# Attention stage: P-tile buffer depth, a plan that carries the logits lookahead across query blocks, and the matching vector-engine issue order

A Trainium2 kernel in raw Bass, reviewed for correctness before it was run.

## The reference

~~~python
import math
import jax, jax.numpy as jnp
from jax import lax
import numpy as np
D_MODEL = 1024
BATCH = 1
SEQ = 2048
DEPTH = 1
HEAD_DIM = 64
A_HEADS = 8
B_HEADS = 8
B_KV_HEADS = 2
IDX_HEADS = 4
IDX_DIM = 64
TOPK_MAX = 256
WINDOW = 128
BLOCK = 128
N_BUCKETS = 32
MAX_DISTANCE = 128
D_FF = 3072
CONV_W = 3
LN_EPS = 1e-5
ALPHA = (2 * DEPTH) ** 0.25
BETA = (8 * DEPTH) ** -0.25
A_Q = A_HEADS * HEAD_DIM
A_KV = HEAD_DIM
IDX_Q = IDX_HEADS * IDX_DIM
IDX_K = IDX_DIM
IDX_W = IDX_HEADS
B_Q = B_HEADS * HEAD_DIM
B_KV = B_KV_HEADS * HEAD_DIM
GATE = 2 * D_MODEL
IN_SIZES = (A_Q, A_KV, A_KV, IDX_Q, IDX_K, IDX_W, B_Q, B_KV, B_KV, GATE)
IN_VALUE_SLOTS = (2, 8)
D_IN = sum(IN_SIZES)
SPLIT_POINTS = tuple(int(c) for c in np.cumsum(IN_SIZES)[:-1])
kernel_name = "hybrid_dsa_swa_sink_gated_deepnorm"
def layer_norm(x, g, b):
    xf = x.astype(jnp.float32)
    mu = jnp.mean(xf, axis=-1, keepdims=True)
    var = jnp.mean(jnp.square(xf - mu), axis=-1, keepdims=True)
    return ((xf - mu) * lax.rsqrt(var + LN_EPS)).astype(x.dtype) * g + b
def t5_bucket(dist):
    max_exact = N_BUCKETS // 2
    d = jnp.maximum(dist, 0)
    df = jnp.maximum(d, 1).astype(jnp.float32)
    large = max_exact + (jnp.log(df / max_exact) / math.log(MAX_DISTANCE / max_exact)
                         * (N_BUCKETS - max_exact)).astype(jnp.int32)
    large = jnp.minimum(large, N_BUCKETS - 1)
    return jnp.where(d < max_exact, d, large)
def sparse_attention(q, k, v, qi, ki, wi, bias_a):
    bsz, s_len = q.shape[0], q.shape[1]
    topk = min(TOPK_MAX, s_len // 4)
    n_blk = s_len // BLOCK
    key_pos = jnp.arange(s_len, dtype=jnp.int32)
    scale = HEAD_DIM ** -0.5
    gather = jax.vmap(lambda t, idx: t[idx])
    def block(n):
        start = n * BLOCK
        qb = lax.dynamic_slice_in_dim(q, start, BLOCK, axis=1)
        qib = lax.dynamic_slice_in_dim(qi, start, BLOCK, axis=1)
        wib = lax.dynamic_slice_in_dim(wi, start, BLOCK, axis=1)
        q_pos = start + jnp.arange(BLOCK, dtype=jnp.int32)
        dots = jnp.einsum('bqhd,bkd->bqhk', qib, ki, preferred_element_type=jnp.float32)
        score = jnp.einsum('bqh,bqhk->bqk', wib.astype(jnp.float32), jax.nn.relu(dots))
        causal = key_pos[None, :] <= q_pos[:, None]
        score = jnp.where(causal[None], score, -jnp.inf)
        _, sel = lax.top_k(score, topk)
        valid = sel <= q_pos[None, :, None]
        kg = gather(k, sel)
        vg = gather(v, sel)
        logits = jnp.einsum('bqhd,bqkd->bhqk', qb, kg,
                            preferred_element_type=jnp.float32) * scale
        bias = bias_a[t5_bucket(q_pos[None, :, None] - sel)]
        logits = logits + jnp.transpose(bias, (0, 3, 1, 2)).astype(jnp.float32)
        logits = jnp.where(valid[:, None], logits, -jnp.inf)
        p = jax.nn.softmax(logits, axis=-1)
        return jnp.einsum('bhqk,bqkd->bqhd', p.astype(v.dtype), vg)
    out = lax.map(block, jnp.arange(n_blk, dtype=jnp.int32))
    return jnp.transpose(out, (1, 0, 2, 3, 4)).reshape(bsz, s_len, A_HEADS * HEAD_DIM)
def sliding_window_attention(q, k, v, sinks, bias_b):
    bsz, s_len = q.shape[0], q.shape[1]
    n_blk = s_len // BLOCK
    grp = B_HEADS // B_KV_HEADS
    scale = HEAD_DIM ** -0.5
    qb = q.reshape(bsz, n_blk, BLOCK, B_KV_HEADS, grp, HEAD_DIM)
    def band(t):
        tp = jnp.pad(t, ((0, 0), (BLOCK, 0), (0, 0), (0, 0)))
        tb = tp.reshape(bsz, n_blk + 1, BLOCK, B_KV_HEADS, HEAD_DIM)
        return jnp.concatenate([tb[:, :-1], tb[:, 1:]], axis=2)
    kb, vb = band(k), band(v)
    logits = jnp.einsum('bnqhgd,bnkhd->bnhgqk', qb, kb,
                        preferred_element_type=jnp.float32) * scale
    i = jnp.arange(BLOCK, dtype=jnp.int32)[:, None]
    j = jnp.arange(2 * BLOCK, dtype=jnp.int32)[None, :]
    dist = i + BLOCK - j
    bias = bias_b[t5_bucket(dist)]
    bias = jnp.transpose(bias, (2, 0, 1)).reshape(B_KV_HEADS, grp, BLOCK, 2 * BLOCK)
    key_pos = jnp.arange(n_blk, dtype=jnp.int32)[:, None, None] * BLOCK - BLOCK + j[None]
    mask = (dist >= 0)[None] & (dist < WINDOW)[None] & (key_pos >= 0)
    logits = jnp.where(mask[None, :, None, None], logits + bias.astype(jnp.float32), -jnp.inf)
    sink = sinks.astype(jnp.float32).reshape(B_KV_HEADS, grp)[None, None, :, :, None, None]
    m = jnp.maximum(jnp.max(logits, axis=-1, keepdims=True), sink)
    e = jnp.exp(logits - m)
    p = e / (jnp.sum(e, axis=-1, keepdims=True) + jnp.exp(sink - m))
    o = jnp.einsum('bnhgqk,bnkhd->bnqhgd', p.astype(v.dtype), vb)
    return o.reshape(bsz, s_len, B_HEADS * HEAD_DIM)
def token_mixer(x, w_in, w_pa, w_pb, w_o, sinks, rel_bias):
    bsz, s_len, _ = x.shape
    z = x @ w_in
    qa, ka, va, qi, ki, wi, qb, kb, vb, gate = jnp.split(z, SPLIT_POINTS, axis=-1)
    wi = wi * (IDX_HEADS ** -0.5 * IDX_DIM ** -0.5)
    ya = sparse_attention(qa.reshape(bsz, s_len, A_HEADS, HEAD_DIM), ka, va,
                          qi.reshape(bsz, s_len, IDX_HEADS, IDX_DIM), ki, wi,
                          rel_bias[:, :A_HEADS])
    yb = sliding_window_attention(qb.reshape(bsz, s_len, B_HEADS, HEAD_DIM),
                                  kb.reshape(bsz, s_len, B_KV_HEADS, HEAD_DIM),
                                  vb.reshape(bsz, s_len, B_KV_HEADS, HEAD_DIM),
                                  sinks, rel_bias[:, A_HEADS:])
    g = jax.nn.sigmoid(gate)
    merged = g[..., :D_MODEL] * (ya @ w_pa) + g[..., D_MODEL:] * (yb @ w_pb)
    return merged @ w_o
def conv_ffn(x, w_up, conv_w, conv_b, w_down):
    s_len = x.shape[1]
    u = x @ w_up
    up = jnp.pad(u, ((0, 0), (CONV_W - 1, 0), (0, 0)))
    c = conv_b + sum(up[:, j:j + s_len] * conv_w[j] for j in range(CONV_W))
    gte, val = c[..., :D_FF], c[..., D_FF:]
    return (jax.nn.gelu(gte) * val) @ w_down
def setup_inputs(seed: int = 0) -> dict:
    key = jax.random.key(seed)
    ks = jax.random.split(key, 16)
    f32 = jnp.float32
    nrm = lambda k, shape, s: jax.random.normal(k, shape, f32) * s
    col_scale = jnp.concatenate([
        jnp.full((n,), BETA if idx in IN_VALUE_SLOTS else 1.0, f32)
        for idx, n in enumerate(IN_SIZES)])
    return {
        "x": nrm(ks[0], (BATCH, SEQ, D_MODEL), 1.0),
        "w_in": nrm(ks[1], (DEPTH, D_MODEL, D_IN), D_MODEL ** -0.5) * col_scale,
        "w_pa": nrm(ks[2], (DEPTH, A_Q, D_MODEL), A_Q ** -0.5 * BETA),
        "w_pb": nrm(ks[3], (DEPTH, B_Q, D_MODEL), B_Q ** -0.5 * BETA),
        "w_o": nrm(ks[4], (DEPTH, D_MODEL, D_MODEL), D_MODEL ** -0.5 * BETA),
        "attn_sinks": nrm(ks[5], (DEPTH, B_HEADS), 0.5),
        "rel_bias": nrm(ks[6], (N_BUCKETS, A_HEADS + B_HEADS), 0.5),
        "ln1_g": 1.0 + nrm(ks[7], (DEPTH, D_MODEL), 0.02),
        "ln1_b": nrm(ks[8], (DEPTH, D_MODEL), 0.02),
        "w_up": nrm(ks[9], (DEPTH, D_MODEL, 2 * D_FF), D_MODEL ** -0.5 * BETA),
        "conv_w": nrm(ks[10], (DEPTH, CONV_W, 2 * D_FF), CONV_W ** -0.5),
        "conv_b": nrm(ks[11], (DEPTH, 2 * D_FF), 0.02),
        "w_down": nrm(ks[12], (DEPTH, D_FF, D_MODEL), D_FF ** -0.5 * BETA),
        "ln2_g": 1.0 + nrm(ks[13], (DEPTH, D_MODEL), 0.02),
        "ln2_b": nrm(ks[14], (DEPTH, D_MODEL), 0.02),
    }
def reference(x, w_in, w_pa, w_pb, w_o, attn_sinks, rel_bias, ln1_g, ln1_b,
              w_up, conv_w, conv_b, w_down, ln2_g, ln2_b):
    for l in range(DEPTH):
        mix = token_mixer(x, w_in[l], w_pa[l], w_pb[l], w_o[l], attn_sinks[l], rel_bias)
        x = layer_norm(ALPHA * x + mix, ln1_g[l], ln1_b[l])
        ffn = conv_ffn(x, w_up[l], conv_w[l], conv_b[l], w_down[l])
        x = layer_norm(ALPHA * x + ffn, ln2_g[l], ln2_b[l])
    return x
_drawn_inputs = setup_inputs
def setup_inputs(seed=0):
    import zlib
    import numpy as np
    out = dict(_drawn_inputs(seed))
    spreads = {}
    factors = {'w_pa': 4.281,
     'w_pb': 3.557,
     'w_o': 2.741,
     'attn_sinks': 29.528,
     'rel_bias': 7.048,
     'ln1_g': 7.754,
     'ln1_b': 8.184,
     'conv_b': 8.0,
     'ln2_g': 7.512,
     'ln2_b': 7.876}
    for name, (base, spread) in spreads.items():
        noise = np.random.default_rng([zlib.crc32(name.encode()), seed]).standard_normal(out[name].shape)
        drawn = base * np.exp(spread * noise) if base else spread * noise
        out[name] = __import__('jax').numpy.asarray(drawn.astype(out[name].dtype))
    for name, factor in factors.items():
        out[name] = (out[name] * factor).astype(out[name].dtype)
    return out
~~~

## The kernel before

This version passed the check below.

Parts that the change does not touch are left out, as marked.

~~~python
from contextlib import ExitStack
import concourse.bass as bass
from concourse import mybir
ALU = mybir.AluOpType
ACT = mybir.ActivationFunctionType
AX = mybir.AxisListType
F32 = mybir.dt.float32
F32R = mybir.dt.float32r
BF16 = mybir.dt.bfloat16
I32 = mybir.dt.int32
P = 128
SEQ, DM, DH = 2048, 1024, 64
NB = SEQ // P
KT = DM // P
HEADS = 8
QW = HEADS * P
IDX_HEADS, TOPK, WINDOW = 4, 256, 128
NBUCKET, MAXDIST = 32, 128
DFF = 3072
FT = DFF // P
ALPHA = 2.0 ** 0.25
EPS = 1e-5
SCALE = DH ** -0.5
C_QA, C_KA, C_QI, C_KI, C_WI, C_QB, C_KB, C_VB, C_G = 0, 512, 640, 896, 960, 964, 1476, 1604, 1732
D_IN = C_G + 2 * DM
NEG = -1.0e30
LOW = -3.0e38
CH = 512
NCH = SEQ // CH
BAND = 384
class Stage:
# ... lines 32 to 41 left out
    def sb(self, name, shape, dt):
        return self.ctx.enter_context(self.nc.sbuf_tensor(f"{self.name}_{name}", shape, dt))
    def ps(self, name, shape, dt=F32):
        return self.ctx.enter_context(self.nc.psum_tensor(f"{self.name}_{name}", shape, dt))
    def sem(self, name):
        self.sems.append(self.nc.alloc_semaphore(f"{self.name}_{name}"))
# ... lines 48 to 88 left out
def stage_project(nc, x, w_in, zt, xhi, xlo, ident):
    with Stage(nc, "prj") as s:
        RX = 3
# ... lines 92 to 102 left out
        G = 2 * NB
        @block.sync
        def _(sp):
# ... lines 106 to 111 left out
            for t, (c0, w) in enumerate(cols):
                sp.wait_ge(ev, NCH * (t + 1))
                sp.dma_start(zt[c0:c0 + w, :], out[0:w].rearrange("p c f -> p (c f)")).then_inc(st, 16)
            sp.wait_ge(st, 16 * len(cols))
        @block.tensor
        def _(pe):
# ... lines 118 to 139 left out
        def _(act):
            for g in range(G):
                b, half = g // 2, g % 2
                act.wait_ge(tr, g + 1)
                act.activation(xhi[:, 4 * half:4 * half + 4, b * P:(b + 1) * P],
                               acc[:, g % 8, :].rearrange("p (j f) -> p j f", j=4), ACT.Copy).then_inc(hi, 1)
                if g == 8:
                    act.wait_ge(ldw, 16)
                    act.activation(whi[:], wraw[:], ACT.Copy).then_inc(whid, 1)
            for i in range(3 * NCH):
                act.wait_ge(mm, i + 1)
                if i >= NCH and i % NCH == 0:
                    act.wait_ge(st, 16 * (i // NCH))
                w = cols[i // NCH][1]
                act.activation(out[0:w, i % NCH, :], acc[0:w, i % 8, :], ACT.Copy).then_inc(ev, 1)
        @block.vector
        def _(dve):
            for g in range(G):
                b, half = g // 2, g % 2
                dve.wait_ge(hi, g + 1)
                dve.tensor_tensor(xlo[:, 4 * half:4 * half + 4, b * P:(b + 1) * P],
                                  acc[:, g % 8, :].rearrange("p (j f) -> p j f", j=4),
                                  f32(xhi[:, 4 * half:4 * half + 4, b * P:(b + 1) * P]), ALU.subtract).then_inc(lo, 1)
            dve.wait_ge(whid, 1)
            dve.tensor_tensor(wlo[:], wraw[:], f32(whi[:]), ALU.subtract).then_inc(wlod, 1)
def stage_index(nc, zt, score, ident):
    with Stage(nc, "idx") as s:
# ... lines 167 to 180 left out
        FIRST = TOPK // P
        work = [(n, c, min(CH, (n + 1) * P - c * CH)) for n in range(FIRST, NB) for c in range(-(-(n + 1) * P // CH))]
        @block.sync
        def _(sp):
# ... lines 185 to 191 left out
            for i, (n, c, w) in enumerate(work):
                sp.wait_ge(ac, i + 1)
                sp.dma_start(score[n, :, c * CH:c * CH + w], sc[:, i % 2, 0:w]).then_inc(st[i % 2], 16)
            sp.wait_ge(st0, 16 * (-(-len(work) // 2)))
            sp.wait_ge(st1, 16 * (len(work) // 2))
        @block.gpsimd
        def _(pool):
# ... lines 199 to 203 left out
        def _(act):
            for i in range(IDX_HEADS + 1):
                act.wait_ge(ld, 32 * (i + 1))
                act.activation(qst[:, i, :] if i < IDX_HEADS else khh[:], raw[:], ACT.Copy).then_inc(rd, 1)
            for i, (n, c, w) in enumerate(work):
                for h in range(IDX_HEADS):
# ... lines 210 to 214 left out
        def _(dve):
            for i in range(IDX_HEADS):
                dve.wait_ge(rd, i + 1)
                dve.tensor_tensor(qst[DH:P, i, :], raw[DH:P], f32(qst[DH:P, i, :]), ALU.subtract).then_inc(sub, 1)
            dve.wait_ge(rd, IDX_HEADS + 1)
            dve.tensor_tensor(klo[:], raw[0:DH], f32(khh[0:DH]), ALU.subtract).then_inc(sub, 1)
            dve.wait_ge(trs, 1)
            dve.tensor_scalar(wi[:], dots[:, 0, 0:NB * IDX_HEADS].rearrange("p (n h) -> p n h", n=NB),
                              IDX_HEADS ** -0.5 * DH ** -0.5, None, ALU.mult).then_inc(wiv, 1)
            dve.wait_ge(wiv, 1)
            dve.wait_ge(trid, 1)
# ... lines 226 to 249 left out
        def _(pe):
# ... lines 251 to 257 left out
            for i, (n, c, w) in enumerate(work):
                for h in range(IDX_HEADS):
# ... lines 260 to 262 left out
                    pe.matmul(o, qst[:, h, n * P:(n + 1) * P], khh[:, c * CH:c * CH + w], start=True, stop=False)
                    pe.matmul(o, qst[0:DH, h, n * P:(n + 1) * P], klo[:, c * CH:c * CH + w], start=False, stop=True).then_inc(mm, 1)
def stage_select(nc, w_in, zt, score, mask, xhi, xlo):
    with Stage(nc, "sel") as s:
# ... lines 267 to 275 left out
        GM = max(len(g) for g in groups)
        WIDE = max(sum((n + 1) * P for n in g) for g in groups)
# ... lines 278 to 291 left out
        def _(sp):
            for g, blocks in enumerate(groups):
# ... lines 294 to 296 left out
                for i, n in enumerate(blocks):
                    w = (n + 1) * P
                    sp.wait_ge(mkd, n - groups[0][0] + 1)
                    sp.dma_start(mask[n, :, 0:w], msk[:, 0:w]).then_inc(stm, 16)
            sp.wait_ge(stm, 16 * sum(len(g) for g in groups))
        @block.scalar
        def _(act):
# ... lines 304 to 306 left out
            def split(t):
                act.wait_ge(ldw[t % 2], 16 * (t // 2 + 1))
                if t >= 2:
                    act.wait_ge(mm, NCH * (t - 1))
                act.activation(whi[:, t % 2], wraw[:, t % 2], ACT.Copy).then_inc(whid, 1)
            load(0)
            load(1)
            split(0)
            for t in range(len(tiles)):
# ... lines 316 to 320 left out
                for c in range(NCH):
                    act.wait_ge(mm, NCH * t + c + 1)
                    if t and c == 0:
                        act.wait_ge(st, 16 * t)
                    act.activation(out[:, c, :], acc[:, 4 * (t % 2) + c, :], ACT.Copy).then_inc(ev, 1)
                act.wait_ge(ev, NCH * (t + 1))
                act.dma_start(zt[tiles[t]:tiles[t] + P, :], out[:].rearrange("p c f -> p (c f)")).then_inc(st, 16)
            act.wait_ge(st, 16 * len(tiles))
        @block.gpsimd
        def _(pool):
            for t in range(len(tiles)):
                pool.wait_ge(whid, t + 1)
                pool.tensor_tensor(wlo[:, t % 2], wraw[:, t % 2], f32(whi[:, t % 2]), ALU.subtract).then_inc(wlod, 1)
        @block.tensor
        def _(pe):
# ... lines 336 to 345 left out
        def _(dve):
# ... lines 347 to 352 left out
            for g, blocks in enumerate(groups):
# ... lines 354 to 372 left out
                STEPS = m + 5
                with dve.Fori(0, 31) as r:
# ... lines 375 to 385 left out
                    dve.wait_ge(dv, v0 + 2 + m)
                    dve.tensor_scalar(okm[:, 0:m], ok[:, 0:m], -1.0, None, ALU.mult).then_inc(dv, 1)
                    dve.wait_ge(dv, v0 + 3 + m)
                    dve.scalar_tensor_tensor(thr[:, 0:m], okm[:, 0:m], bit[:, 0:1], thr[:, 0:m], ALU.bitwise_and, ALU.bitwise_or).then_inc(dv, 1)
                    dve.wait_ge(dv, v0 + 4 + m)
                    dve.tensor_scalar(bit[:, 0:1], bit[:, 0:1], 1, None, ALU.logical_shift_right).then_inc(dv, 1)
                    dve.wait_ge(dv, v0 + 5 + m)
                n_dv += 31 * STEPS
# ... lines 394 to 409 left out
                        dve.wait_ge(stm, n_st)
                    dve.tensor_scalar(msk[:, 0:w], sel[:, 0:w], -1.0, -NEG, ALU.add, ALU.mult).then_inc(mkd, 1)
                    n_st += 16
def stage_attend(nc, kind, zt, mask, bands, sinks, yt, ident):
    with Stage(nc, f"att{kind}") as s:
        KV = 1 + kind
        AHEAD = 1 + kind
        NQ = AHEAD + 1
        C_Q = C_QB if kind else C_QA
        KROW = [C_KB, C_KB + DH] if kind else [C_KA]
        VROW = C_VB if kind else C_KA
        khh = s.sb("khh", [P, KV, SEQ], F32R)
        klo = s.sb("klo", [P, KV, SEQ], F32R)
        vhi = s.sb("vhi", [P, KV, NB, P], F32R)
        vlo = s.sb("vlo", [P, KV, NB, P], F32R)
        bhi = s.sb("bhi", [P, 2, QW], F32R)
        blo = s.sb("blo", [P, 2, QW], F32R)
        bq = s.sb("bq", [P, HEADS, 2 * P], BF16)
        raw = s.sb("raw", [P, 2, QW], F32)
        qst = s.sb("qst", [P, NQ, QW], F32R)
        q2 = s.sb("q2", [P, NQ, QW], F32R)
        pf = s.sb("pf", [P, 2, QW], F32)
        phi = s.sb("phi", [P, 2, QW], F32R)
        plo = s.sb("plo", [P, 2, QW], F32R)
        msk = s.sb("msk", [P, 2, SEQ], BF16)
        cm = s.sb("cm", [P, 2 * P], BF16)
        cm0 = s.sb("cm0", [P, 2 * P], BF16)
        idb = s.sb("idb", [P, P], BF16)
        idr = s.sb("idr", [P, P], F32R)
        nid = s.sb("nid", [P, P], F32)
        irep = s.sb("irep", [P, CH], BF16)
        ones = s.sb("ones", [P, P], F32R)
        dg = s.sb("dg", [P, QW], F32R)
        aux = s.sb("aux", [P, QW], F32)
        y = s.sb("y", [P, 4, P], F32)
        junk = s.sb("junk", [P, 2, CH], BF16)
        mx = s.sb("mx", [P, HEADS, NCH], F32)
        mm8 = s.sb("mm8", [P, HEADS], F32)
        snk = s.sb("snk", [P, HEADS], F32)
        sq = s.ps("sq", [P, 2, CH])
        stp = s.ps("stp", [P, 2, QW])
        ov = s.ps("ov", [P, QW])
        names = ("ld", "rnd", "kdone", "tp", "tpe", "vdone", "bdone", "c0", "cst", "snkl", "lq0", "lq1", "lm0", "lm1",
                 "qr", "qd", "sa", "sqd", "sqr", "dvl", "dgd", "nm", "q2d", "es", "std", "ex", "ph", "pl", "pv", "yd", "sty")
        S = {n: s.sem(n) for n in names}
        block = s.block()
        flat = pf[:].rearrange("p a b -> p (a b)")
        banks = stp[:].rearrange("p a b -> p (a b)")
        keys = [list(range(max(0, n - 1) if kind else 0, n + 1)) for n in range(NB)]
        if kind:
            tops = [[(h, 0) for h in range(0, HEADS, 2)] for n in range(NB)]
        else:
            tops = [[(h, c) for h in range(HEADS) for c in range(-(-(n + 1) * P // CH))] for n in range(NB)]
        plan = []
        for n in range(AHEAD):
            plan += [("q", n, 0)] + [("top", n, x) for x in tops[n]] + [("max", n, 0)]
        for n in range(NB):
            ahead = n + AHEAD
            todo = list(tops[ahead]) if ahead < NB else []
            if todo:
                plan.append(("q", ahead, 0))
            per = -(-len(todo) // max(1, len(keys[n]) - 1))
            plan.append(("logits", n, 0))
            for i in range(len(keys[n])):
                if i + 1 < len(keys[n]):
                    plan.append(("logits", n, i + 1))
                take, todo = todo[:per], todo[per:]
                plan += [("top", ahead, x) for x in take]
                if take and not todo:
                    plan.append(("max", ahead, 0))
                plan.append(("values", n, i))
        first_step = [sum(len(x) for x in keys[:n]) for n in range(NB + 1)]
        top_end = [sum(len(q) for q in tops[:n + 1]) for n in range(NB)]
        top_no, bank, before, users = {}, {}, {}, [None, None]
        for op, n, x in plan:
            if op == "top":
                k = len(top_no) % 2
                bank[(n, x)], before[(n, x)] = k, [users[k]]
                top_no[(n, x)] = len(top_no)
                users[k] = ("top", n, x)
            elif op == "max":
                before[n] = list(users)
                users = [("max", n, 0)] * 2
        @block.sync
        def _(sp):
            for i in range(KV):
                if i:
                    sp.wait_ge(S["kdone"], i)
                for half in range(2):
                    sp.dma_start(flat[half * DH:(half + 1) * DH], zt[KROW[i]:KROW[i] + DH, :]).then_inc(S["ld"], 16)
            sp.wait_ge(S["kdone"], KV)
            sp.dma_start(flat, zt[VROW:VROW + P, :]).then_inc(S["ld"], 16)
            sp.wait_ge(S["tp"], 4)
            for near in range(2):
                src = bass.AP(tensor=bands.tensor, offset=(8 * kind) * P * BAND + P - 1 + P * near,
                              ap=[[BAND - 1, P], [P * BAND, HEADS], [1, P]])
                sp.dma_start(pf[:, near, :].rearrange("p (h q) -> p h q", h=HEADS), src).then_inc(S["ld"], 16)
            sp.wait_ge(S["bdone"], 1)
            src = bass.AP(tensor=bands.tensor, offset=(16 + 8 * kind) * P * BAND + P - 1,
                          ap=[[BAND - 1, P], [P * BAND, HEADS], [1, 2 * P]])
            sp.dma_start(flat.rearrange("p (h q) -> p h q", h=HEADS), src).then_inc(S["ld"], 16)
            sp.dma_start(snk[:], sinks.rearrange("(o h) -> o h", o=1).broadcast_to([P, HEADS])).then_inc(S["snkl"], 16)
            for n in range(NB + AHEAD):
                if n < NB:
# ... lines 514 to 519 left out
                    if n >= 2 and not kind:
                        sp.wait_ge(S["pv"], first_step[n - 1])
                        sp.dma_start(msk[:, n % 2, 0:(n + 1) * P], mask[n, :, 0:(n + 1) * P]).then_inc(S[f"lm{n % 2}"], 16)
                if n >= AHEAD:
                    b = n - AHEAD
                    sp.wait_ge(S["yd"], b + 1)
                    sp.dma_start(yt[kind, :, b * P:(b + 1) * P].rearrange("(a p) q -> p a q", p=P), y[:]).then_inc(S["sty"], 16)
            sp.wait_ge(S["sty"], 16 * NB)
        @block.gpsimd
        def _(pool):
# ... lines 530 to 538 left out
        def _(act):
            for i in range(KV):
                act.wait_ge(S["ld"], 32 * (i + 1))
                act.activation(khh[:, i, :], flat, ACT.Copy).then_inc(S["rnd"], 1)
            for t in range(4):
                act.wait_ge(S["tp"], t + 1)
                src = banks[:, t * CH:(t + 1) * CH].rearrange("p (n c) -> p n c", n=4)
                for g in range(KV):
                    c = g * DH if kind else DH
                    act.activation(vhi[:, g, 4 * t:4 * t + 4, 0:DH], src[:, :, c:c + DH], ACT.Copy).then_inc(S["tpe"], 1)
            act.wait_ge(S["ld"], 32 * KV + 16 + 32)
            act.activation(bhi[:].rearrange("p a b -> p (a b)"), flat, ACT.Copy).then_inc(S["rnd"], 1)
            act.wait_ge(S["ld"], 32 * KV + 16 + 32 + 16)
            act.activation(bq[:].rearrange("p a b -> p (a b)"), flat, ACT.Copy).then_inc(S["bdone"], 1)
            def queries(n):
                act.wait_ge(S[f"lq{n % 2}"], 32 * (n // 2 + 1))
                if n >= NQ:
                    act.wait_ge(S["std"], first_step[n - NQ + 1])
                act.activation(qst[:, n % NQ, :], raw[:, n % 2, :], ACT.Copy, scale=SCALE).then_inc(S["qr"], 1)
                act.activation(q2[0:DH, n % NQ, :], raw[0:DH, n % 2, :], ACT.Copy, scale=SCALE).then_inc(S["qr"], 1)
            def exponential(n, i):
                k = first_step[n] + i
                act.wait_ge(S["std"], k + 1)
                if k >= 2:
                    act.wait_ge(S["pv"], k - 1)
                    act.wait_ge(S["pl"], k - 1)
                act.activation(pf[:, k % 2, :], stp[:, k % 2, :], ACT.Exp).then_inc(S["ex"], 1)
                act.wait_ge(S["ex"], k + 1)
                act.activation(phi[:, k % 2, :], pf[:, k % 2, :], ACT.Copy).then_inc(S["ph"], 1)
                if kind and i == len(keys[n]) - 1:
                    act.wait_ge(S["sa"], n + 1)
                    act.activation(aux[DH:P, :], aux[DH:P, :], ACT.Exp).then_inc(S["es"], 1)
            act.wait_ge(S["bdone"], 2)
            for op, n, x in plan:
                if op == "q":
                    queries(n)
                elif op == "logits":
                    exponential(n, x)
                elif op == "max":
                    act.wait_ge(S["nm"], n + 1)
                    act.activation(q2[DH:P, n % NQ, :], sq[DH:P].rearrange("p a b -> p (a b)"), ACT.Copy).then_inc(S["q2d"], 1)
        @block.vector
        def _(dve):
            dve.wait_ge(S["c0"], 1)
            for i in range(KV):
                dve.wait_ge(S["rnd"], i + 1)
                dve.tensor_tensor(klo[0:DH, i, :], flat[0:DH], f32(khh[0:DH, i, :]), ALU.subtract).then_inc(S["kdone"], 1)
            for t in range(4):
                src = banks[:, t * CH:(t + 1) * CH].rearrange("p (n c) -> p n c", n=4)
                for g in range(KV):
                    c = g * DH if kind else DH
                    dve.wait_ge(S["tpe"], KV * (t + 1))
                    dve.tensor_tensor(vlo[:, g, 4 * t:4 * t + 4, 0:DH], src[:, :, c:c + DH], f32(vhi[:, g, 4 * t:4 * t + 4, 0:DH]),
                                      ALU.subtract).then_inc(S["vdone"], 1)
            dve.wait_ge(S["rnd"], KV + 1)
            dve.tensor_tensor(blo[:].rearrange("p a b -> p (a b)"), flat, f32(bhi[:].rearrange("p a b -> p (a b)")),
                              ALU.subtract).then_inc(S["bdone"], 1)
            dve.tensor_copy(idb[:], ident[:]).then_inc(S["cst"], 1)
            dve.tensor_copy(idr[:], ident[:]).then_inc(S["cst"], 1)
            dve.tensor_scalar(nid[:], ident[:], -1.0, None, ALU.mult).then_inc(S["cst"], 1)
            dve.tensor_copy(irep[:].rearrange("p (a b) -> p a b", a=4),
                            ident[:].rearrange("p (a b) -> p a b", a=1).broadcast_to([P, 4, P])).then_inc(S["cst"], 1)
# ... lines 601 to 608 left out
            def maxima(n, x):
# ... lines 610 to 612 left out
                if kind:
                    w = P * min(2, n + 1)
                    dve.tensor_reduce(mm8[:, h:h + 2], sq[:, k, :].rearrange("p (a b) -> p a b", a=2)[:, :, 0:w],
                                      AX.X, ALU.max).then_inc(S["sqr"], 1)
                    return
                w = min(CH, (n + 1) * P - c * CH)
# ... lines 619 to 627 left out
            def negmax(n):
                dve.wait_ge(S["sqr"], top_end[n])
                if kind:
                    link(dve.tensor_tensor(mm8[:], mm8[:], snk[:], ALU.max))
                else:
                    link(dve.tensor_reduce(mm8[:], mx[:, :, 0:-(-(n + 1) * P // CH)], AX.X, ALU.max))
                if n:
                    dve.wait_ge(S["nm"], n)
                dve.tensor_tensor(dg[:].rearrange("p (h q) -> p h q", h=HEADS),
                                  nid[:].rearrange("p (o q) -> p o q", o=1).broadcast_to([P, HEADS, P]),
                                  mm8[:].rearrange("p (h o) -> p h o", o=1).broadcast_to([P, HEADS, P]),
                                  ALU.mult).then_inc(S["dgd"], 1)
            def low_part(n, i):
                k = first_step[n] + i
                if kind and i == len(keys[n]) - 1:
                    dve.wait_ge(S["q2d"], n + 1)
                    dve.tensor_tensor(aux[DH:P].rearrange("p (h q) -> p h q", h=HEADS),
                                      f32(q2[DH:P, n % NQ, :]).rearrange("p (h q) -> p h q", h=HEADS),
                                      snk[DH:P].rearrange("p (h o) -> p h o", o=1).broadcast_to([DH, HEADS, P]),
                                      ALU.add).then_inc(S["sa"], 1)
                dve.wait_ge(S["ph"], k + 1)
                if k >= 2:
                    dve.wait_ge(S["pv"], k - 1)
                dve.tensor_tensor(plo[:, k % 2, :], pf[:, k % 2, :], f32(phi[:, k % 2, :]), ALU.subtract).then_inc(S["pl"], 1)
            def finish(n):
                dve.wait_ge(S["pv"], first_step[n + 1])
                if kind:
                    dve.wait_ge(S["es"], n + 1)
                    link(dve.tensor_tensor(aux[DH:P, :], ov[DH:P, :], aux[DH:P, :], ALU.add))
                    link(dve.reciprocal(aux[0:DH, :], aux[DH:P, :]))
                else:
                    link(dve.reciprocal(aux[0:DH, :], ov[DH:P, :]))
                if n:
                    dve.wait_ge(S["sty"], 16 * n)
                o4 = ov[0:DH].rearrange("p (a e q) -> p a e q", a=4, e=2)
                r4 = aux[0:DH].rearrange("p (a e q) -> p a e q", a=4, e=2)
                link(dve.tensor_tensor(y[0:DH], o4[:, :, 0, :], r4[:, :, 0, :], ALU.mult))
                dve.tensor_tensor(y[DH:P], o4[:, :, 1, :], r4[:, :, 1, :], ALU.mult).then_inc(S["yd"], 1)
            for op, n, x in plan:
                if op == "q":
                    dve.wait_ge(S["qr"], 2 * (n + 1))
                    dve.scalar_tensor_tensor(qst[DH:P, n % NQ, :], raw[DH:P, n % 2, :], SCALE, f32(qst[DH:P, n % NQ, :]),
                                             ALU.mult, ALU.subtract).then_inc(S["qd"], 1)
                elif op == "logits":
                    low_part(n, x)
                elif op == "top":
                    maxima(n, x)
                elif op == "max":
                    negmax(n)
                elif x == len(keys[n]) - 1:
                    finish(n)
        @block.tensor
        def _(pe):
            pe.wait_ge(S["ld"], 32 * KV + 16)
            for t in range(4):
                for b in range(4):
                    n = 4 * t + b
                    last = pe.transpose(banks[:, n * P:(n + 1) * P], flat[:, n * P:(n + 1) * P], ident[:])
                last.then_inc(S["tp"], 1)
            pe.wait_ge(S["vdone"], 4 * KV)
            pe.wait_ge(S["bdone"], 2)
            pe.wait_ge(S["kdone"], KV)
            pe.wait_ge(S["cst"], 8)
            def free(key):
                for prev in before[key]:
                    if prev and prev[0] == "top":
                        pe.wait_ge(S["sqr"], top_no[prev[1:]] + 1)
                    elif prev:
                        pe.wait_ge(S["q2d"], prev[1] + 1)
            def dots(n, x):
                h, c = x
                k = bank[(n, x)]
# ... lines 700 to 718 left out
            def spread(n):
# ... lines 720 to 723 left out
                last.then_inc(S["nm"], 1)
            def logits(n, i):
                j = keys[n][i]
                k = first_step[n] + i
                near = n - j if n - j < 2 else None
                if k >= 2:
                    pe.wait_ge(S["ex"], k - 1)
                pe.wait_ge(S["q2d"], n + 1)
                masked = not kind and (n >= 2 or near == 0)
# ... lines 733 to 736 left out
                    pe.matmul(o, khh[:, ks, j * P:(j + 1) * P], qst[:, n % NQ, cols], start=True, stop=False)
                    last = pe.matmul(o, klo[0:DH + 1, ks, j * P:(j + 1) * P], q2[0:DH + 1, n % NQ, cols], start=False,
                                     stop=near is None and not masked)
                    if masked:
                        m = msk[:, n % 2, j * P:(j + 1) * P] if n >= 2 else cm[:, P:2 * P]
                        last = pe.matmul(o, m, irep[:], start=False, stop=near is None)
                    if near is not None:
                        pe.matmul(o, idr[:], bhi[:, near, cols], start=False, stop=False)
                        last = pe.matmul(o, idr[:], blo[:, near, cols], start=False, stop=True)
                last.then_inc(S["std"], 1)
            def values(n, i):
                j = keys[n][i]
                k = first_step[n] + i
                first, final = i == 0, i == len(keys[n]) - 1
                pe.wait_ge(S["ph"], k + 1)
                pe.wait_ge(S["pl"], k + 1)
                if first and n:
                    pe.wait_ge(S["yd"], n)
                for g in range(2):
                    cols = slice(g * CH, (g + 1) * CH)
                    v1, v2 = vhi[:, g * kind, j, :], vlo[:, g * kind, j, :]
                    pe.matmul(ov[:, cols], v1, phi[:, k % 2, cols], start=first, stop=False)
                    pe.matmul(ov[:, cols], v1, plo[:, k % 2, cols], start=False, stop=False)
                    last = pe.matmul(ov[:, cols], v2, phi[:, k % 2, cols], start=False, stop=final)
                last.then_inc(S["pv"], 1)
            for op, n, x in plan:
                if op == "top":
                    dots(n, x)
                elif op == "max":
                    spread(n)
                elif op == "logits":
                    logits(n, x)
                elif op == "values":
                    values(n, x)
def stage_merge(nc, x, zt, yt, w_pa, w_pb, w_o, ln_g, ln_b, x1):
    with Stage(nc, "mrg") as s:
        NQ, TQ = 4, CH
        wor = s.sb("wor", [P, KT, P], F32)
        woh = s.sb("woh", [P, KT, DM], F32R)
        wol = s.sb("wol", [P, KT, DM], F32R)
        yr = s.sb("yr", [P, 2, 4, TQ], F32)
        yh = s.sb("yh", [P, 2, 4, TQ], F32R)
        yl = s.sb("yl", [P, 2, 4, TQ], F32R)
        pr = s.sb("pr", [P, 2, 4, P], F32)
        ph = s.sb("ph", [P, 2, 4, P], F32R)
# ... lines 782 to 799 left out
        S = {n: s.sem(n) for n in names}
        block = s.block()
        @block.sync
        def _(sp):
            for i, v in enumerate((ln_g, ln_b)):
                sp.dma_start(gb[:, i, :], v.broadcast_to([P, DM])).then_inc(S["gbl"], 16)
            for q in range(NQ):
# ... lines 807 to 825 left out
                for t in range(4):
# ... lines 827 to 830 left out
                    if v:
                        sp.wait_ge(S["od"], v)
                        sp.dma_start(x1[(v - 1) * P:v * P, :], o[:]).then_inc(S["st"], 16)
            sp.wait_ge(S["od"], NB)
            sp.dma_start(x1[(NB - 1) * P:NB * P, :], o[:]).then_inc(S["st"], 16)
            sp.wait_ge(S["st"], 16 * NB)
        @block.scalar
        def _(act):
            for q in range(NQ):
# ... lines 840 to 842 left out
                for a in range(2):
                    act.activation(yh[:, a], yr[:, a], ACT.Copy).then_inc(S["yr"], 1)
                for m in range(KT):
                    u = q * KT + m
                    act.wait_ge(S["pld"], 32 * (u + 1))
                    if u:
                        act.wait_ge(S["ab"], u)
                    act.activation(ph[:], pr[:], ACT.Copy).then_inc(S["pr"], 1)
                    act.wait_ge(S["gl"], 32 * (u + 1))
                    if u:
                        act.wait_ge(S["mu"], 2 * u)
                    act.activation(sg[:], gr[:], ACT.Sigmoid).then_inc(S["sgd"], 1)
                    if q == 0:
                        act.wait_ge(S["wl"], 16 * (m + 1))
                        act.activation(woh[:, :, m * P:(m + 1) * P], wor[:], ACT.Copy).then_inc(S["wr"], 1)
                    act.wait_ge(S["md"], u + 1)
                    if q and m == 0:
                        act.wait_ge(S["mo"], 4 * q)
                    act.activation(mh[:, m, :], mf[:], ACT.Copy).then_inc(S["mr"], 1)
        @block.vector
        def _(dve):
# ... lines 864 to 871 left out
            for q in range(NQ):
                for a in range(2):
                    dve.wait_ge(S["yr"], 2 * q + a + 1)
                    dve.tensor_tensor(yl[:, a], yr[:, a], f32(yh[:, a]), ALU.subtract).then_inc(S["ys"], 1)
                for m in range(KT):
                    u = q * KT + m
                    dve.wait_ge(S["pr"], u + 1)
                    dve.tensor_tensor(pl[:], pr[:], f32(ph[:]), ALU.subtract).then_inc(S["ps"], 1)
                    if q == 0:
                        dve.wait_ge(S["wr"], m + 1)
                        dve.tensor_tensor(wol[:, :, m * P:(m + 1) * P], wor[:], f32(woh[:, :, m * P:(m + 1) * P]),
                                          ALU.subtract).then_inc(S["ws"], 1)
                    dve.wait_ge(S["ab"], u + 1)
                    dve.wait_ge(S["sgd"], u + 1)
# ... lines 886 to 889 left out
                    dve.wait_ge(S["mr"], u + 1)
                    dve.tensor_tensor(ml[:, m, :], mf[:], f32(mh[:, m, :]), ALU.subtract).then_inc(S["mu"], 2)
                for t in range(4):
                    v = 4 * q + t
# ... lines 894 to 900 left out
                    link(dve.bn_aggr(mv[:], stat[:]))
                    dve.tensor_scalar(mv[:, 1:2], mv[:, 1:2], EPS, None, ALU.add).then_inc(S["ms"], 1)
                    dve.wait_ge(S["pw"], v + 1)
                    link(dve.tensor_scalar(r[:], r[:], mv[:, 0:1], rstd[:], ALU.subtract, ALU.mult))
# ... lines 905 to 942 left out
def stage_ffn(nc, x1, w_up, conv_w, conv_b, w_down, ln_g, ln_b, ident, out):
    with Stage(nc, "ffn") as s:
        NH, TH = 2, SEQ // 2
        TB = TH // P
        G, R = 2, 3
        NS = FT
# ... lines 949 to 973 left out
        S = {n: s.sem(n) for n in names}
        block = s.block()
        NG = NS // G
# ... lines 977 to 1015 left out
        def _(act):
            def up_weights(k, a):
                act.wait_ge(S[f"ul{a}"], 16 * (k + 1))
                act.activation(uh[:, a], ur[:, a], ACT.Copy).then_inc(S["uhd"], 1)
            up_weights(0, 0)
            up_weights(0, 1)
            for hf in range(NH):
                for g in range(2 * TB):
                    b, half = g // 2, g % 2
                    act.wait_ge(S["tr"], hf * 2 * TB + g + 1)
                    act.activation(xh[:, 4 * half:4 * half + 4, b * P:(b + 1) * P],
                                   dn[:].rearrange("p a b -> p (a b)")[:, (g % 4) * CH:(g % 4 + 1) * CH].rearrange("p (j f) -> p j f", j=4),
                                   ACT.Copy).then_inc(S["xhd"], 1)
                for t in range(NS):
                    k = hf * NS + t
                    for a in range(2):
                        act.wait_ge(S["um"], 2 * k + a + 1)
                        act.wait_ge(S["cl1"], 2 * k + a + 1)
                        act.activation(u[:, a, 2:TH + 2], up[:, a, :], ACT.Copy).then_inc(S["ue"], 1)
                        if k + 1 < NH * NS:
                            up_weights(k + 1, a)
# ... lines 1037 to 1039 left out
                    if k >= R:
                        act.wait_ge(S["dm"], TB * ((k - R) // G + 1))
                    act.activation(hh[:, k % R, :], c[:, 0, :], ACT.Copy).then_inc(S["hr"], 1)
                    act.wait_ge(S["dld"], 16 * (k + 1))
                    if k // G:
                        act.wait_ge(S["dm"], TB * (k // G))
                    act.activation(dh[:, t % G, :], dr[:], ACT.Copy).then_inc(S["dhd"], 1)
        @block.vector
        def _(dve):
# ... lines 1049 to 1059 left out
            def up_weights(k, a):
                dve.wait_ge(S["uhd"], 2 * k + a + 1)
                dve.tensor_tensor(ul[:, a], ur[:, a], f32(uh[:, a]), ALU.subtract).then_inc(S["uld"], 1)
            dve.memset(mhalf[:], -0.5).then_inc(S["mhd"], 1)
            up_weights(0, 0)
            up_weights(0, 1)
            dve.wait_ge(S["cl"], 96)
            for hf in range(NH):
                for g in range(2 * TB):
# ... lines 1069 to 1071 left out
                    dve.tensor_tensor(xl[:, 4 * half:4 * half + 4, b * P:(b + 1) * P],
                                      dn[:].rearrange("p a b -> p (a b)")[:, (g % 4) * CH:(g % 4 + 1) * CH].rearrange("p (j f) -> p j f", j=4),
                                      f32(dst), ALU.subtract).then_inc(S["xld"], 1)
                dve.wait_ge(S["tr"], (hf + 1) * 2 * TB)
                link(dve.tensor_scalar(acc[:], acc[:], ALPHA, None, ALU.mult))
# ... lines 1077 to 1170 left out
def build(nc, x, w_in, w_pa, w_pb, w_o, attn_sinks, rel_bias, ln1_g, ln1_b, w_up, conv_w, conv_b, w_down, ln2_g, ln2_b,
          onehot, out):
    zt = nc.dram_tensor("zt", (D_IN, SEQ), F32).ap()
    score = nc.dram_tensor("score", (NB, P, SEQ), F32).ap()
    mask = nc.dram_tensor("mask", (NB, P, SEQ), BF16).ap()
    bands = nc.dram_tensor("bands", (2, 16, P, BAND), F32).ap()
    yt = nc.dram_tensor("yt", (2, HEADS * DH, SEQ), F32).ap()
    x1 = nc.dram_tensor("x1", (SEQ, DM), F32).ap()
    with nc.sbuf_tensor("ident", [P, P], F32) as ident, nc.sbuf_tensor("zero", [P, P], F32) as zero:
        with nc.semaphore("idz") as idz, nc.semaphore("idd") as idd, nc.Block() as block:
# ... lines 1181 to 1188 left out
        with nc.sbuf_tensor("xhi", [P, KT, SEQ], F32R) as xhi, nc.sbuf_tensor("xlo", [P, KT, SEQ], F32R) as xlo:
# ... lines 1190 to 1214 left out
_INS = ["x", "w_in", "w_pa", "w_pb", "w_o", "attn_sinks", "rel_bias", "ln1_g", "ln1_b", "w_up", "conv_w", "conv_b",
        "w_down", "ln2_g", "ln2_b"]
def kernel(**inputs):
# ... lines 1218 to 1223 left out
    for name in _INS:
        a = _np.ascontiguousarray(inputs[name])
        arrays[f"in_{name}_dram"] = a
        args.append(nc.dram_tensor(f"in_{name}_dram", a.shape, _mybir.dt.from_np(a.dtype), kind="ExternalInput").ap())
    arrays["in_onehot_dram"] = _onehot()
    args.append(nc.dram_tensor("in_onehot_dram", (65, 2, BAND), F32, kind="ExternalInput").ap())
    out = nc.dram_tensor("out_0_dram", (1, SEQ, DM), F32, kind="ExternalOutput").ap()
# ... lines 1231 to 1234 left out
~~~

## The change

The attention stage should stop draining at each query-block boundary. The plan now issues the next block's first logits before the current block's last values step. The vector engine computes each step's low part one plan entry later, after the running maxima. The sparse branch gets a third slot for the exponentials and their two halves, while the windowed branch keeps two.

~~~diff
--- before.py
+++ after.py
@@ -427,11 +427,12 @@
         bq = s.sb("bq", [P, HEADS, 2 * P], BF16)
         raw = s.sb("raw", [P, 2, QW], F32)
         qst = s.sb("qst", [P, NQ, QW], F32R)
         q2 = s.sb("q2", [P, NQ, QW], F32R)
-        pf = s.sb("pf", [P, 2, QW], F32)
-        phi = s.sb("phi", [P, 2, QW], F32R)
-        plo = s.sb("plo", [P, 2, QW], F32R)
+        PS = 3 - kind
+        pf = s.sb("pf", [P, PS, QW], F32)
+        phi = s.sb("phi", [P, PS, QW], F32R)
+        plo = s.sb("plo", [P, PS, QW], F32R)
         msk = s.sb("msk", [P, 2, SEQ], BF16)
         cm = s.sb("cm", [P, 2 * P], BF16)
         cm0 = s.sb("cm0", [P, 2 * P], BF16)
         idb = s.sb("idb", [P, P], BF16)
@@ -452,9 +453,9 @@
         names = ("ld", "rnd", "kdone", "tp", "tpe", "vdone", "bdone", "c0", "cst", "snkl", "lq0", "lq1", "lm0", "lm1",
                  "qr", "qd", "sa", "sqd", "sqr", "dvl", "dgd", "nm", "q2d", "es", "std", "ex", "ph", "pl", "pv", "yd", "sty")
         S = {n: s.sem(n) for n in names}
         block = s.block()
-        flat = pf[:].rearrange("p a b -> p (a b)")
+        flat = pf[:, 0:2].rearrange("p a b -> p (a b)")
         banks = stp[:].rearrange("p a b -> p (a b)")
         keys = [list(range(max(0, n - 1) if kind else 0, n + 1)) for n in range(NB)]
         if kind:
             tops = [[(h, 0) for h in range(0, HEADS, 2)] for n in range(NB)]
@@ -462,23 +463,27 @@
             tops = [[(h, c) for h in range(HEADS) for c in range(-(-(n + 1) * P // CH))] for n in range(NB)]
         plan = []
         for n in range(AHEAD):
             plan += [("q", n, 0)] + [("top", n, x) for x in tops[n]] + [("max", n, 0)]
-        for n in range(NB):
+        order = [(n, i) for n in range(NB) for i in range(len(keys[n]))]
+        plan.append(("logits", 0, 0))
+        for g, (n, i) in enumerate(order):
             ahead = n + AHEAD
-            todo = list(tops[ahead]) if ahead < NB else []
-            if todo:
-                plan.append(("q", ahead, 0))
-            per = -(-len(todo) // max(1, len(keys[n]) - 1))
-            plan.append(("logits", n, 0))
-            for i in range(len(keys[n])):
-                if i + 1 < len(keys[n]):
-                    plan.append(("logits", n, i + 1))
-                take, todo = todo[:per], todo[per:]
-                plan += [("top", ahead, x) for x in take]
-                if take and not todo:
-                    plan.append(("max", ahead, 0))
-                plan.append(("values", n, i))
+            if i == 0:
+                todo = list(tops[ahead]) if ahead < NB else []
+                per = -(-len(todo) // max(1, len(keys[n]) - 1))
+                if todo:
+                    plan.append(("q", ahead, 0))
+            nxt = order[g + 1] if g + 1 < len(order) else None
+            if nxt and nxt[0] == n:
+                plan.append(("logits", *nxt))
+            take, todo = todo[:per], todo[per:]
+            plan += [("top", ahead, x) for x in take]
+            if take and not todo:
+                plan.append(("max", ahead, 0))
+            if nxt and nxt[0] != n:
+                plan.append(("logits", *nxt))
+            plan.append(("values", n, i))
         first_step = [sum(len(x) for x in keys[:n]) for n in range(NB + 1)]
         top_end = [sum(len(q) for q in tops[:n + 1]) for n in range(NB)]
         top_no, bank, before, users = {}, {}, {}, [None, None]
         for op, n, x in plan:
@@ -558,14 +563,14 @@
                 act.activation(q2[0:DH, n % NQ, :], raw[0:DH, n % 2, :], ACT.Copy, scale=SCALE).then_inc(S["qr"], 1)
             def exponential(n, i):
                 k = first_step[n] + i
                 act.wait_ge(S["std"], k + 1)
-                if k >= 2:
-                    act.wait_ge(S["pv"], k - 1)
-                    act.wait_ge(S["pl"], k - 1)
-                act.activation(pf[:, k % 2, :], stp[:, k % 2, :], ACT.Exp).then_inc(S["ex"], 1)
+                if k >= PS:
+                    act.wait_ge(S["pv"], k - PS + 1)
+                    act.wait_ge(S["pl"], k - PS + 1)
+                act.activation(pf[:, k % PS, :], stp[:, k % 2, :], ACT.Exp).then_inc(S["ex"], 1)
                 act.wait_ge(S["ex"], k + 1)
-                act.activation(phi[:, k % 2, :], pf[:, k % 2, :], ACT.Copy).then_inc(S["ph"], 1)
+                act.activation(phi[:, k % PS, :], pf[:, k % PS, :], ACT.Copy).then_inc(S["ph"], 1)
                 if kind and i == len(keys[n]) - 1:
                     act.wait_ge(S["sa"], n + 1)
                     act.activation(aux[DH:P, :], aux[DH:P, :], ACT.Exp).then_inc(S["es"], 1)
             act.wait_ge(S["bdone"], 2)
@@ -645,11 +650,11 @@
                                       f32(q2[DH:P, n % NQ, :]).rearrange("p (h q) -> p h q", h=HEADS),
                                       snk[DH:P].rearrange("p (h o) -> p h o", o=1).broadcast_to([DH, HEADS, P]),
                                       ALU.add).then_inc(S["sa"], 1)
                 dve.wait_ge(S["ph"], k + 1)
-                if k >= 2:
-                    dve.wait_ge(S["pv"], k - 1)
-                dve.tensor_tensor(plo[:, k % 2, :], pf[:, k % 2, :], f32(phi[:, k % 2, :]), ALU.subtract).then_inc(S["pl"], 1)
+                if k >= PS:
+                    dve.wait_ge(S["pv"], k - PS + 1)
+                dve.tensor_tensor(plo[:, k % PS, :], pf[:, k % PS, :], f32(phi[:, k % PS, :]), ALU.subtract).then_inc(S["pl"], 1)
             def finish(n):
                 dve.wait_ge(S["pv"], first_step[n + 1])
                 if kind:
                     dve.wait_ge(S["es"], n + 1)
@@ -663,20 +668,23 @@
                 r4 = aux[0:DH].rearrange("p (a e q) -> p a e q", a=4, e=2)
                 link(dve.tensor_tensor(y[0:DH], o4[:, :, 0, :], r4[:, :, 0, :], ALU.mult))
                 dve.tensor_tensor(y[DH:P], o4[:, :, 1, :], r4[:, :, 1, :], ALU.mult).then_inc(S["yd"], 1)
             for op, n, x in plan:
+                if op == "logits" and n == 0 and x == 0:
+                    low_part(0, 0)
                 if op == "q":
                     dve.wait_ge(S["qr"], 2 * (n + 1))
                     dve.scalar_tensor_tensor(qst[DH:P, n % NQ, :], raw[DH:P, n % 2, :], SCALE, f32(qst[DH:P, n % NQ, :]),
                                              ALU.mult, ALU.subtract).then_inc(S["qd"], 1)
-                elif op == "logits":
-                    low_part(n, x)
                 elif op == "top":
                     maxima(n, x)
                 elif op == "max":
                     negmax(n)
-                elif x == len(keys[n]) - 1:
-                    finish(n)
+                elif op == "values":
+                    if x == len(keys[n]) - 1:
+                        finish(n)
+                    if first_step[n] + x + 1 < len(order):
+                        low_part(*order[first_step[n] + x + 1])
         @block.tensor
         def _(pe):
             pe.wait_ge(S["ld"], 32 * KV + 16)
             for t in range(4):
@@ -754,11 +762,11 @@
                     pe.wait_ge(S["yd"], n)
                 for g in range(2):
                     cols = slice(g * CH, (g + 1) * CH)
                     v1, v2 = vhi[:, g * kind, j, :], vlo[:, g * kind, j, :]
-                    pe.matmul(ov[:, cols], v1, phi[:, k % 2, cols], start=first, stop=False)
-                    pe.matmul(ov[:, cols], v1, plo[:, k % 2, cols], start=False, stop=False)
-                    last = pe.matmul(ov[:, cols], v2, phi[:, k % 2, cols], start=False, stop=final)
+                    pe.matmul(ov[:, cols], v1, phi[:, k % PS, cols], start=first, stop=False)
+                    pe.matmul(ov[:, cols], v1, plo[:, k % PS, cols], start=False, stop=False)
+                    last = pe.matmul(ov[:, cols], v2, phi[:, k % PS, cols], start=False, stop=final)
                 last.then_inc(S["pv"], 1)
             for op, n, x in plan:
                 if op == "top":
                     dots(n, x)
~~~

## The check

The check is the build for the chip, then a run in the instruction-level simulator with its race detector on. The run must end, and the outputs must be finite and agree with the reference within bounds. The ways it can end:

A. it passes
B. a data race: two accesses to the same memory (SBUF, PSUM or DRAM) that nothing orders, a PSUM bank conflict among them
C. a semaphore race: a wait that different increments can meet, or an increment or clear that is not ordered with a wait and can change what the wait sees
D. deadlock or hang: instructions wait on each other for ever, whether the build finds the cycle, the simulator stops, or the run times out
E. NaN or inf turns up in an output or on the way
F. wrong values: finite, but they differ from the reference by more than the check allows
G. a read of memory that was never written or still holds another tile's data, or an access out of bounds
H. the build refuses the kernel: no space, an operand or instruction that the hardware rules do not allow, or a check of the builder such as low-precision accumulation
I. the chip stops the program with an error

## The review, before the run

**Slot reuse in `pf`, `phi`, `plo` (PS = 3 for kind 0, 2 for kind 1).**
- The scalar engine writes slot `k % PS` after `pv >= k - PS + 1` and `pl >= k - PS + 1`. Values and low part of step k-PS are then complete.
- That `pl` also covers the scalar engine's own Copy read of the old `pf`, because `low_part` waited on `ph`.
- `plo` is rewritten after `pv >= k - PS + 1`.
- Every visible index moved to `% PS`. `stp` stays on `k % 2`, and PE still waits `ex >= k - 1`.
- Steps 0 to PS-1 need no slot wait. Setup touches only slots 0 and 1 through `flat`, and `act.wait_ge(S["bdone"], 2)` closes that use.

**`flat`.** `pf[:, 0:2]` has strides (QW, 1) inside a partition, so the merge to 2048 contiguous elements is legal. The partition step is one tensor row (3072).

**Space.** Kind 0 comes to about 140 KB per partition with `ident` and `zero`. Kind 1, unchanged, needs about 169 KB and already built. Both are under the roughly 208 KiB usable that the Trainium skill's SBUF page gives. PSUM is unchanged at 2+4+2 banks.

**Plan completeness.**
- Logits are emitted once for (0,0) and once per non-empty `nxt`, so k stays monotone, as do values.
- In kind 0, `per = ceil(len / n)` empties `todo` by step n-1. `max(n+1)` therefore precedes `logits(n+1, 0)`; for n = 0 all 8 tops go in the single step.
- In kind 1, all 4 tops go in step 0.
- With `ahead >= NB`, `per` is 0 and nothing is emitted.

**Deadlock, kind 0.**
- PE runs `logits(1,0)`, `values(0,0)`, `logits(1,1)`, tops(2), max(2), `values(1,0)`, `logits(2,0)`, `values(1,1)`.
- DVE runs `low_part(0)`, q(1), maxima, negmax, `finish(0)`, `low_part(1)`, q(2), and so on.
- `finish(n)` needs `pv >= first_step[n+1]`. The last values step needs only `low_part(n, last)`, issued before that finish.
- PE's earlier `logits(n+1,0)` needs `ex` of step k-2 and `q2d >= n+2`. Both are produced without `finish(n)`.
- Sync loads q(n+1) and mask(n+1) after `yd >= n`, that is `finish(n-1)`, which precedes every consumer.

**Deadlock, kind 1.** This place deserves the least trust.
- `exponential(n,1)` blocks the scalar engine on `sa >= n+1`. That increment now sits behind maxima(n+2) and negmax(n+2) on DVE.
- Those need `qr` from `queries(n+2)`, which the scalar engine runs before `exponential(n,1)`.
- They also need `q2d >= n+2` from max(n+1), which ran in the previous block, and `nm >= n+2` from spread(n+1).
- None needs max(n+2), the only scalar entry behind the block. `low_part` raises `sa` before it waits on `ph`. No cycle.
- For n = 0 the single key makes `low_part(0,0)` raise `sa` directly.

**`aux` (kind 1).** `low_part(n,1)` follows `finish(n-1)` on DVE. That finish waited `es >= n`, and its reads of `aux[DH:P]` are linked. Safe.

**`qst`, `q2`.** `queries` waits `std >= first_step[n - NQ + 1]`. The kind 1 DVE read of `q2[DH:P]` is closed by the scalar wait on `sa` in `exponential(n,1)`, before max(n+3). Safe.

**`ov`, `y`.** PE's first values step of a block waits `yd >= n`. `finish` waits `sty >= 16 * n`. Only the logits moved across the boundary, and they write other banks. The PSUM page's bank-and-quadrant rule is kept.

**`sq` banks.** `before` is rebuilt from the plan, and tops and maxes keep their relative order. Safe.

**`msk`.** The load waits `pv >= first_step[n-1]`, so logits n-2 are done with the slot. Dots(n+1) always precede `logits(n+1,0)` on PE. The mask-arrival wait is not in the visible part of `logits`; it may be in a part that is not shown, such as `dots` or `maxima`. Any of these positions still works.

**Semaphore races.** Each of `lq0`/`lq1` and `lm0`/`lm1` keeps one load in flight per parity. `sty` is serialised by `finish`.

**Numerics.** The same operations run per step, with the same accumulation order in `ov`. `start=first` and `stop=final` are unchanged.

Chances: A 89, B 3, C 1, D 4, E 0.5, F 1, G 0.5, H 1, I 0.

Forecast: A

## The result

The version passed the check.

## Which parts matter

Each of these was run through the same check:

- the change without its part at lines 562 to 567 (from `if k >= 2:`) of the kernel before: read memory that it had not written, or went out of bounds ("RuntimeError: Attempt to read data for sbuf tensor att0_pf (id: 56) accessed memory that's potentially conflicting with /   - xlo (line 1197, ")
- the change without its part at lines 649 to 667 (from `if k >= 2:`) of the kernel before: deadlocked ("DeadlockException: Deadlock detected! / simulate(): machine quiescent with 22 timeline(s) still parked — deadlock: /   core 0 I-12586: parked on SemWait { wait: SyncWait { sync_type: semaphore, id: 96, ant_name: Some("barrier_Pool_Activation_PE_DVE_SP_gather"), wait_mode: sem_ge_imm, wait_value: Some(4), wait_reg: None }, receive_overhead_ns: 8 }")
- the change without its part at lines 677 to 760 (from `elif x == len(keys[n]) - 1:`) of the kernel before: deadlocked ("DeadlockException: Deadlock detected! / simulate(): machine quiescent with 16 timeline(s) still parked — deadlock: /   core 0 I-12295: parked on SemWait { wait: SyncWait { sync_type: semaphore, id: 96, ant_name: Some("barrier_Pool_Activation_PE_DVE_SP_gather"), wait_mode: sem_ge_imm, wait_value: Some(4), wait_reg: None }, receive_overhead_ns: 8 }")

## Why

The change holds because three parts agree: one slot index on every engine, one low part per step, and a plan that puts each wait after what can satisfy it.

**Slots of `pf`, `phi`, `plo`.** In kind 0, PS is 3. From step 3 on the scalar engine writes slot `k % PS` only after `act.wait_ge(S["pv"], k - PS + 1)` and the same count on `pl`. At k = 3 both waits ask for 1, so values(0) and low part 0 are finished with slot 0. Steps 0 to 2 need no slot wait, since setup used only `pf[:, 0:2]` through `flat` and `act.wait_ge(S["bdone"], 2)` closes that use.

The run with the scalar part left out shows what a half-converted index does. The scalar engine then writes `k % 2` while DVE and PE read `k % 3`. Step 2 is block 1's second key, because first_step[1] is 1. There `low_part` reads `pf[:, 2]`, which nothing wrote. The tool reports a read of `att0_pf` that potentially conflicts with `xlo`.

**One low part per step.** The plan loop on DVE now calls `low_part(*order[first_step[n] + x + 1])` at each `values` entry but the last. Step 0 has no predecessor, so it needs the explicit `low_part(0, 0)`.

The run without lines 649 to 667 drops that call together with the new depth in `low_part`, and it deadlocks.
- In the kind 0 plan PE reaches `values(0, 0)` after max(1) and `logits(1, 0)`, and waits for `pl >= 1`.
- DVE at the same entry runs `finish(0)` first, waiting for `pv >= 1`. Its next low part comes after that.
- PE holds `pv` and DVE holds `pl`, so each waits for the other.

The cycle follows from the missing call by the code. Dropping only the depth was not run.

**The branch on `values`.** The old last branch, `elif x == len(keys[n]) - 1:`, relied on `logits` being caught above it. With that branch gone, a `logits` entry for a block's last key would fall into `finish`. The run without lines 677 to 760 leaves that old test and PE's `k % 2` index in place and also drops the `low_part` call at the `values` entries, and it deadlocks.
- Block 0 has one key, so at `logits(0, 0)` DVE does `low_part(0, 0)` and then `finish(0)`, waiting for `pv >= 1`. The maxima of the next block in the plan come later on DVE.
- PE must issue those tops before `values(0, 0)`. The first of them already waits on `qd`, which DVE would raise at the `q` entry, after `finish(0)`.

**Lookahead across blocks.** `logits(n+1, 0)` now precedes the last `values` of block n. It needs `q2d >= n + 2`. All tops and the max of the blocks it needs are placed earlier: `per` empties `todo` before a kind 0 block ends, and kind 1 is two blocks ahead. It also needs `ex >= k - 1`, which does not depend on `finish(n)`. The first `values` of each block after block 0 still waits `pe.wait_ge(S["yd"], n)`, so `ov` is not overwritten before `finish` has read it.

**Kind 1 and `sa`.** The scalar engine waits for `sa >= n + 1` inside the last exponential of block n. DVE raises `sa` in `low_part` before its own wait on `ph`, and the maxima ahead of it need no later scalar work.

**Not settled.** The new plan beside the old vector order, the old plan beside the new order, and the allocation lines alone were not run. The tool's deadlock text names only a barrier wait, so both cycles are read from the code. Most of `dots`, `maxima` and `spread`, and parts of `logits`, are not shown.

## On a chip

The simulator pass leaves open whether the chip gives the same values and whether the lookahead saves time; nothing shown ran on a chip. The Trainium skill's PSUM page says that two engines on one bank and quadrant at once raise a collision error; in the visible code the moved logits, from step 2 on, wait for `ex >= k - 1`, which the exponential of step k - 2, the reader of the same `stp` half, raises, so that ordering rests on semaphores rather than on simulator timing. The line that picks the logits' output is not shown.

## The review in hindsight

The review was right. The step that decided it was tracing PE and DVE side by side through block boundaries and observing that "The last values step needs only `low_part(n, last)`, issued before that finish." That rules out the cycle between `pl` and `pv` which the code gives for the second left-out run.

Its slot paragraph, "Every visible index moved to `% PS`", closes the fault that the first left-out run showed. The kind 1 argument that `sa` is raised before the wait on `ph` also stands.

One small gap is real. Under plan completeness it counted `logits` and `values` entries but did not state that `low_part` runs exactly once per step, nor that the explicit `low_part(0, 0)` is what starts the chain. It also did not remark that the last branch had to become `elif op == "values":` once the `logits` branch was removed. Its trace used the right order in both places, so the forecast did not suffer.

## What to carry to other kernels

When a step's work moves to the entry of the step before it, check that step 0 is still started explicitly and that every step is issued exactly once; with the part holding the opening call left out, this kernel deadlocked. When a branch is removed from a dispatch chain, check what its entries now fall into. When a ring gets deeper, change the index on the writer and on every reader together, because a half-converted ring can read a slot that nobody wrote.
